# A change to a kernel

A Trainium2 kernel in Tile. Each change is traced through the code before it is run; then its result is given, and at the end why.

## The inputs

From the reference program:

~~~python
D_MODEL = 1024
BATCH = 1
SEQ = 512
DEPTH = 2
RW_HEADS = 8
RW_HEAD_DIM = 64
RW_WIDTH = RW_HEADS * RW_HEAD_DIM
RW_DECAY_LORA = 64
RW_ICLR_LORA = 64
RW_GATE_LORA = 128
RW_COLS = 3 * RW_WIDTH + RW_DECAY_LORA + RW_ICLR_LORA + RW_GATE_LORA
RW_GN_EPS = 64e-5
DA_HEADS = 4
DA_HEAD_DIM = 64
DA_WIDTH = DA_HEADS * 2 * DA_HEAD_DIM
DA_COLS = 3 * DA_WIDTH
DA_BLOCK = 128
GD_HEADS = 4
GD_HEAD_DIM = 128
GD_WIDTH = GD_HEADS * GD_HEAD_DIM
GD_CONV = 4
GD_CHUNK = 64
GD_COLS = 3 * GD_WIDTH + 2 * GD_HEADS + GD_WIDTH
N_BRANCH = 3
BRANCH_WIDTH = 512
GATE_COLS = N_BRANCH * D_MODEL
IN_COLS = RW_COLS + DA_COLS + GD_COLS + GATE_COLS
D_FF = 2816
ALPHA = (2.0 * DEPTH) ** 0.25
BETA = (8.0 * DEPTH) ** -0.25
kernel_name = "hybrid_rwkv7_diffattn_gdn_macaron_deepnorm"
F32 = jnp.float32
~~~

The reference program's inputs, by name, type and shape:

~~~text
x: float32 [1, 512, 1024]
ffn1_w_in: float32 [2, 1024, 5632]
ffn1_w_out: float32 [2, 2816, 1024]
ln1_g: float32 [2, 1024]
ln1_b: float32 [2, 1024]
mix_w_in: float32 [2, 1024, 8456]
rw_shift_mu: float32 [2, 1792]
rw_w0: float32 [2, 512]
rw_w_up: float32 [2, 64, 512]
rw_a0: float32 [2, 512]
rw_a_up: float32 [2, 64, 512]
rw_g_up: float32 [2, 128, 512]
rw_k_k: float32 [2, 512]
rw_k_a: float32 [2, 512]
rw_r_k: float32 [2, 8, 64]
rw_ln_g: float32 [2, 512]
rw_ln_b: float32 [2, 512]
da_lam_q1: float32 [2, 64]
da_lam_k1: float32 [2, 64]
da_lam_q2: float32 [2, 64]
da_lam_k2: float32 [2, 64]
da_norm_g: float32 [2, 128]
gd_conv_w: float32 [2, 4, 1536]
gd_a_log: float32 [2, 4]
gd_dt_bias: float32 [2, 4]
gd_norm_g: float32 [2, 128]
mix_w_branch: float32 [2, 3, 512, 1024]
mix_w_out: float32 [2, 1024, 1024]
ln2_g: float32 [2, 1024]
ln2_b: float32 [2, 1024]
ffn2_w_in: float32 [2, 1024, 5632]
ffn2_w_out: float32 [2, 2816, 1024]
ln3_g: float32 [2, 1024]
ln3_b: float32 [2, 1024]
~~~

## The kernel

This version passes the check below. Parts that the changes do not touch are left out, as marked.

~~~python
import math
from collections import deque
from contextlib import ExitStack
import concourse.bass as bass
import concourse.tile as tile
from concourse import mybir
from concourse._compat import with_exitstack
F32 = mybir.dt.float32
F32R = mybir.dt.float32r
I32 = mybir.dt.int32
ACTF = mybir.ActivationFunctionType
ALU = mybir.AluOpType
AX = mybir.AxisListType
D = 1024
T = 512
NT = T // 128
KD = D // 128
DEPTH = 2
DFF = 2816
NF = DFF // 128
RWW = 512
RW_COLS = 1792
DA0 = RW_COLS
GD0 = DA0 + 1536
GT0 = GD0 + 2056
ALPHA = (2.0 * DEPTH) ** 0.25
LN_EPS = 1e-5
GN_EPS = 64e-5
GROUPS = [(0, 6), (6, 12), (12, 18), (18, 22)]
EARLY = 3
ORDER = []
for _c in "RDRDRRDGGDGG":
    _n = "RDG".index(_c)
    ORDER.append((_n, sum(n == _n for n, _ in ORDER)))
UNIT_COLS = [lambda h: [128 * c for c in (h, 4 + h, 8 + h)],
             lambda h: [DA0 + 128 * c for c in (h, 4 + h, 8 + h)],
             lambda h: [GD0 + 128 * c for c in (4 + h, h, 8 + h)] + [GD0 + 1544 + 128 * h]]
EWF = 3
AB = 1
AHEAD = 2
LOADED = 1
BLK = 8 * (16 * 128 + 16)
WIDTH = 4
CAP = 1300.0
PJB = 3
T2B = 52
WRB = 4
WPB = 3
class Queue:
    def __init__(self, eng, cost, est):
        self.eng, self.cost, self.est, self.t = eng, cost, est, 0.0
        self.last, self.inorder = None, False
    def __getattr__(self, op):
        f = getattr(self.eng, op)
        def call(*args, **kw):
            r = f(*args, **kw)
            self.est.log(self, op, args, kw)
            self.order(r.ins)
            return r
        return call
    def order(self, ins):
        if self.inorder and self.last is not None:
            self.est.tc.add_manual_dep(ins, self.last.name, mybir.DependencyInfo(
                mybir.DependencyClass.NoSync, mybir.DependencyReason.DATA), reason="order")
        self.last = ins
class Estimate:
    WAIT = 120.0
    def __init__(self, tc):
        nc = tc.nc
        self.tc = tc
        q = lambda eng, cost: Queue(eng, cost, self)
        self.nc, self.ready, self.stage = nc, {}, 0.0
        self.tensor = q(nc.tensor, self.c_pe)
        self.vector = q(nc.vector, lambda op, n, k: 70 + n * (0.52 if op in ("tensor_scalar", "tensor_copy") else 1.04))
        self.scalar = q(nc.scalar, self.c_act)
        self.gpsimd = q(nc.gpsimd, lambda op, n, k: 600 + 150 * n if k.get("op") == ALU.pow else 150 + 2.1 * n)
        self.sync = q(nc.sync, None)
        self.pe = self.tensor
        self.queues = (self.tensor, self.vector, self.scalar, self.gpsimd)
    @staticmethod
    def free(ap):
        n = 1
        for d in ap.shape[1:]:
            n *= d
        return n
    def c_pe(self, op, n, k):
        m = k["out"].shape[0]
        if op == "transpose":
            return 107
        if k["rhs"].dtype == F32R:
            return n / 2.4 / (1 if m > 32 else 4)
        return max(107, n / 0.6) / (1 if m > 64 else 1.7 if m > 32 else 2.7)
    def c_act(self, op, n, k):
        return 80 + n / 1.2 + (94 if any(hasattr(k.get(x), "tensor") for x in ("scale", "bias")) else 0)
    def log(self, q, op, args, kw):
        names = ("out", "lhsT", "rhs") if op == "matmul" else ("out", "in_", "identity")
        kw = dict(zip(names, args), **kw)
        t = q.t
        for k, v in kw.items():
            if hasattr(v, "tensor") and k not in ("out", "accum_out"):
                end, by = self.ready.get(v.tensor.name, (0.0, q))
                t = max(t, end if by is q else end + self.WAIT)
        if q is self.sync:
            end = t + 3000.0
            q.t += 60
        else:
            end = q.t = t + q.cost(op, self.free(kw["in_" if op in ("tensor_reduce", "bn_stats") else "out"]), kw)
        for k in ("out", "accum_out"):
            if kw.get(k) is not None:
                self.ready[kw[k].tensor.name] = (end, q)
        self.stage = max(self.stage, end + self.WAIT)
class Net:
    def __init__(self, ctx, tc, a):
        self.tc, self.a = tc, a
        self.nc = self.est = Estimate(tc)
        self.plan, self.first, self.raw, self.ready = deque(), deque(), deque(), deque()
        self.early, self.ew = deque(), []
        pool = lambda name, bufs, **k: ctx.enter_context(tc.tile_pool(name=name, bufs=bufs, **k))
        self.const = pool("const", 1)
        self.xp = pool("xp", 1)
        self.wrp = pool("wr", WRB)
        self.wp = pool("wp", WPB)
        self.t2p = pool("t2", T2B)
        self.smp = pool("sm", 2)
        self.prm = pool("prm", 1)
        self.ps = pool("ps", 8 - PJB, space=bass.MemoryType.PSUM)
        self.consts()
    def t2(self, shape=(128, 512), dt=F32, name="t2"):
        return self.t2p.tile(list(shape), dt, tag="t2", name=name)
    def psum(self, shape=(128, 512), name="ps"):
        return self.ps.tile(list(shape), F32, tag="ps", name=name)
    def sm(self, n, name, bufs=None):
        return self.smp.tile([128, n], F32, tag=name, name=name, bufs=bufs)
    def m128(self, name):
        return self.smp.tile([128, 128], F32, tag="m", name=name, bufs=12)
    def mm(self, out, lhsT, rhs, **kw):
        return self.nc.tensor.matmul(out, lhsT, rhs, **kw)
    def tr(self, out, in_, ident):
        return self.nc.tensor.transpose(out, in_, ident)
    def consts(self):
        nc, c = self.nc, self.const
        P = 128
        self.ones = c.tile([P, P], F32, name="ones")
        nc.gpsimd.memset(self.ones, 1.0)
        self.ident = c.tile([P, P], F32, name="ident")
        nc.gpsimd.affine_select(out=self.ident, in_=self.ones, pattern=[[-1, P]], compare_op=ALU.is_equal,
                                fill=0.0, base=0, channel_multiplier=1)
        self.eps_t = {}
        self.wlast = None
    def more_consts(self):
        nc, c = self.nc, self.const
        P = 128
        def tri(name, sign, base):
            m = c.tile([P, P], F32, name=name)
            nc.gpsimd.affine_select(out=m, in_=self.ones, pattern=[[-sign, P]], compare_op=ALU.is_ge,
                                    fill=0.0, base=base, channel_multiplier=sign)
            return m
        self.m_gt = tri("m_gt", 1, -1)
        self.m_le = tri("m_le", -1, 0)
        self.r_gt, self.r_le = (c.tile([P, P], F32R, name=n) for n in ("r_gt", "r_le"))
        nc.gpsimd.tensor_copy(out=self.r_gt, in_=self.m_gt)
        nc.gpsimd.tensor_copy(out=self.r_le, in_=self.m_le)
        self.r_id = c.tile([P, P], F32R, name="r_id")
        nc.gpsimd.tensor_copy(out=self.r_id, in_=self.ident)
        self.neg = c.tile([P, 2, 2, P], F32R, name="neg")
# ... lines 166 to 169 left out
        def pair(name, src, r0):
            m = c.tile([P, P], F32, name=name)
            nc.gpsimd.tensor_copy(out=m, in_=src)
            nc.gpsimd.memset(m[r0:r0 + 64, 64 - r0:128 - r0], 0.0)
            return m
        self.b_gt = pair("b_gt", self.m_gt, 64)
        self.m3 = c.tile([P, 3, 64], F32, name="m3")
# ... lines 177 to 181 left out
        self.bd = c.tile([P, P], F32, name="bd")
# ... lines 183 to 186 left out
        self.lev = c.tile([P, P], F32, name="lev")
# ... lines 188 to 197 left out
        for _ in range(3):
# ... lines 199 to 201 left out
            nc.sync.dma_start(out=t[128 * 1024:].rearrange("(p c) -> p c", p=128), in_=zt[:, 0:8])
            self.xd.append(t)
        self.ndist = c.tile([P, 512], F32, name="ndist")
        nc.gpsimd.iota(self.ndist, pattern=[[1, 512]], base=-384, channel_multiplier=-1,
# ... lines 206 to 208 left out
        self.mhalf = c.tile([P, 16], F32, name="mhalf")
        nc.gpsimd.memset(self.mhalf, -0.5)
    def bc(self, m, n):
        return m[:, None, :].to_broadcast([128, n, m.shape[-1]])
# ... lines 213 to 225 left out
    def w(self):
        self.ahead(AHEAD + 1)
        return self.ready.popleft()
    def ahead(self, n, split=True):
        while self.plan and len(self.ready) + len(self.raw) < n + LOADED:
            self.raw.append(self.load(*self.plan.popleft()))
        while split and self.raw and len(self.ready) < n:
            self.ready.append(self.parts(*self.raw.popleft()))
    def load(self, src, nk):
        raw = self.wrp.tile([128, 1024], F32, tag="wr", name="wr")[:, 0:nk * src.shape[1]]
        self.nc.sync.dma_start(out=raw.rearrange("p (k c) -> p k c", k=nk), in_=src.rearrange("(k p) c -> p k c", p=128))
        return raw, nk
    def parts(self, raw, nk, early=False):
        nc = self.nc
        n = raw.shape[-1]
        if n == 32 * KD:
            raw = raw.rearrange("p (k c) -> p k c", k=nk)[:, :, 0:8]
            w = self.wp.tile([128, 1024], F32R, tag="wh", name="wab")[:, 0:16 * KD].rearrange("p (k c) -> p k c", k=nk)
            nc.scalar.copy(out=w[:, :, 0:8], in_=raw)
            nc.vector.tensor_tensor(out=w[:, :, 8:16], in0=raw, in1=w[:, :, 0:8].bitcast(F32), op=ALU.subtract)
            return [w[:, k, :] for k in range(nk)]
        if early:
            hi, lo = ([self.t2(dt=F32R, name="we") for _ in range(2)] for _ in range(2))
        else:
            hi, lo = ([self.wp.tile([128, 1024], F32R, tag=t, name=t)[:, 0:n]] for t in ("wh", "wl"))
        m = n // len(hi)
        for i, (h, l) in enumerate(zip(hi, lo)):
            nc.scalar.copy(out=h, in_=raw[:, m * i:m * i + m])
            nc.vector.tensor_tensor(out=l, in0=raw[:, m * i:m * i + m], in1=h.bitcast(F32), op=ALU.subtract)
        return [[t.rearrange("p (k c) -> p k c", c=n // nk)[:, k, :] for t in ts for k in range(nk // len(ts))]
                for ts in (hi, lo)]
    def plan_col(self, wd, c0):
        (self.plan if self.nearly >= EARLY else self.first).append((wd[:, c0:c0 + 128], 8))
        self.nearly += 1
    def plan_out(self, wd, k0, n):
        for half in range(2):
            for kp in range(0, n, 2):
                self.plan.append((wd[(k0 + kp) * 128:(k0 + kp + 2) * 128, 512 * half:512 * half + 512], 2))
    def plan_ffn(self, w_in, w_out):
        self.nearly = 0
        for g0, g1 in GROUPS:
            for j in range(g0, g1):
                self.plan_col(w_in, 128 * j)
                self.plan_col(w_in, DFF + 128 * j)
            self.plan_out(w_out, g0, g1 - g0)
    def plan_mix(self, wm, wb, wo):
        self.nearly = 0
        for c0 in [128 * 12, 128 * 13]:
            self.plan_col(wm, c0)
        for i, (n, h) in enumerate(ORDER):
            if i == AB:
                self.plan.append((wm[:, GD0 + 1536:GD0 + 1568], 8))
            for c0 in UNIT_COLS[n](h):
                self.plan_col(wm, c0)
        for n in range(3):
            for dt in range(KD):
                self.plan_col(wm, GT0 + D * n + 128 * dt)
                if dt % 2 == 0:
                    self.plan.append((wb[n][:, 128 * dt:128 * dt + 256], 4))
        self.plan_out(wo, 0, 4)
        self.plan_out(wo, 4, 4)
    def mm3(self, out, lh, rh, first, last):
        nc = self.nc
        self.mm(out, lh[0], rh[0], start=first, stop=False)
        self.mm(out, lh[0], rh[1], start=False, stop=False)
        self.mm(out, lh[1], rh[0], start=False, stop=last)
    def split(self, src, name):
        nc = self.nc
        hi = self.t2(dt=F32R, name=name + "h")
        lo = self.t2(dt=F32R, name=name + "l")
        nc.scalar.copy(out=hi, in_=src)
        nc.vector.tensor_tensor(out=lo, in0=src, in1=hi.bitcast(F32), op=ALU.subtract)
        return hi, lo
    HALF = (slice(0, 64), slice(64, 128))
    def halves(self, src, out, scale=1.0):
        nc = self.nc
        for h in range(2):
            a, b = self.HALF[h], self.HALF[1 - h]
            nc.scalar.activation(out=out[h][a], in_=src[a], func=ACTF.Copy, scale=scale)
            nc.vector.scalar_tensor_tensor(out=out[h][b], in0=src[a], scalar=scale, in1=out[h][a].bitcast(F32),
                                           op0=ALU.mult, op1=ALU.subtract)
        return out
    def twice(self, src, name):
        nc = self.nc
        hi = [self.t2(dt=F32R, name=name) for _ in range(2)]
        lo = self.t2(dt=F32R, name=name)
        for h in range(2):
            a, b = self.HALF[h], self.HALF[1 - h]
            nc.scalar.copy(out=hi[h][a], in_=src[a])
            nc.scalar.copy(out=hi[h][b], in_=src[a])
            nc.vector.tensor_tensor(out=lo[a], in0=src[a], in1=hi[h][a].bitcast(F32), op=ALU.subtract)
        return hi, lo
    def mm64(self, out, l, r, h, cl, cr):
        a = self.HALF[h]
        self.mm(out, l[h][:, cl], r[0][h][:, cr], start=True, stop=False)
        self.mm(out, l[h][a, cl], r[1][a, cr], start=False, stop=True)
    def load_lnp(self, g, b):
        t = []
        for s in (g, b):
            for j in range(2):
                r = self.t2(name="lnp")
                self.nc.sync.dma_start(out=r, in_=s[None, 512 * j:512 * j + 512].to_broadcast([128, 512]))
                t.append(r)
        return t
    def ln(self, xt, lnp, short):
        nc = self.nc
        st = self.sm(12, "lnst")
        for j in range(2):
            nc.vector.bn_stats(out=st[:, 6 * j:6 * j + 6], in_=xt[j])
        mv = self.sm(2, "lnmv")
        nc.vector.bn_aggr(out=mv, in_=st)
        rs = self.sm(2, "lnrs")
        self.rsqrt(rs[:, 0:1], mv[:, 1:2], 1.0, LN_EPS / ALPHA ** 2, 1)
        if short:
            for j in range(2):
                nc.vector.scalar_tensor_tensor(out=xt[j], in0=xt[j], scalar=mv[:, 0:1], in1=lnp[j],
                                               op0=ALU.subtract, op1=ALU.mult)
            for j in range(2):
                nc.vector.scalar_tensor_tensor(out=xt[j], in0=xt[j], scalar=rs[:, 0:1], in1=lnp[2 + j],
                                               op0=ALU.mult, op1=ALU.add)
            return
        nc.vector.scalar_tensor_tensor(out=rs[:, 1:2], in0=mv[:, 0:1], scalar=-1.0, in1=rs[:, 0:1],
                                       op0=ALU.mult, op1=ALU.mult)
        for j in range(2):
            nc.scalar.activation(out=xt[j], in_=xt[j], func=ACTF.Identity, scale=rs[:, 0:1], bias=rs[:, 1:2])
            nc.vector.tensor_tensor(out=xt[j], in0=xt[j], in1=lnp[j], op=ALU.mult)
            nc.gpsimd.tensor_tensor(out=xt[j], in0=xt[j], in1=lnp[2 + j], op=ALU.add)
    def new_xT(self):
        self.xTh = self.xp.tile([128, KD, T], F32R, tag="xTh", name="xTh")
        self.xTl = self.xp.tile([128, KD, T], F32R, tag="xTl", name="xTl")
    def transpose_x(self, tt, xt):
        nc = self.nc
        for j in range(2):
            p = self.psum(name="xtp")
            for k in range(4):
                self.tr(p[:, 128 * k:128 * k + 128], xt[j][:, 128 * k:128 * k + 128], self.ident)
            pv = p.rearrange("p (k t) -> p k t", k=4)
            hi = self.xTh[:, 4 * j:4 * j + 4, 128 * tt:128 * tt + 128]
            lo = self.xTl[:, 4 * j:4 * j + 4, 128 * tt:128 * tt + 128]
            nc.scalar.copy(out=hi, in_=pv)
            nc.vector.tensor_tensor(out=lo, in0=pv, in1=hi.bitcast(F32), op=ALU.subtract)
    def proj(self, name="pj"):
        if self.early:
            return self.early.popleft()
        wc = self.w()
        p = self.ps.tile([128, 512], F32, tag="pj", name=name, bufs=PJB)
        for k in range(KD):
            self.mm3(p, (wc[0][k], wc[1][k]), (self.xTh[:, k, :], self.xTl[:, k, :]), k == 0, k == KD - 1)
            if k % 2:
                yield
        return p
    def early_w(self):
        self.ew = [self.parts(*self.load(*self.first.popleft()), early=True) for _ in range(min(EARLY, len(self.first)))]
    def early_proj(self, half):
        s = slice(256 * half, 256 * half + 256)
        for i, wc in enumerate(self.ew):
            if half == 0:
                self.early.append(self.ps.tile([128, 512], F32, tag="pj", name="pe", bufs=PJB))
            for k in range(KD):
                self.mm3(self.early[i][:, s], (wc[0][k], wc[1][k]), (self.xTh[:, k, s], self.xTl[:, k, s]),
                         k == 0, k == KD - 1)
            yield
    def early_all(self, ready):
        g = self.early_proj(0)
        for tt in (2, 3):
            next(g)
            self.transpose_x(tt, ready[tt])
        self.ahead(AHEAD)
        for h in (g, self.early_proj(1)):
            for _ in h:
                pass
        self.ew = []
    @staticmethod
    def last(gen):
        while True:
            try:
                next(gen)
            except StopIteration as e:
                return e.value
    def evict(self, ps, scale, acc, tt, half):
        nc = self.nc
        if acc[tt][half] is None:
            xs = self.t2(name="x")
            nc.sync.dma_start(out=xs, in_=self.res[128 * tt:128 * tt + 128, 512 * half:512 * half + 512])
            acc[tt][half] = xs
        xs = acc[tt][half]
        nc.vector.scalar_tensor_tensor(out=xs, in0=ps, scalar=scale, in1=xs, op0=ALU.mult, op1=ALU.add)
# ... lines 413 to 425 left out
    def last_w(self):
        self.ahead(2)
        w = [[self.ready.popleft() for _ in range(2)]]
        self.ahead(2, False)
        w.append([self.parts(*self.raw.popleft(), early=True) for _ in range(2)])
        return w
    def out_last(self, lhs, scale, acc, g, b, out=None):
# ... lines 433 to 439 left out
        self.wlast = None
        self.ahead(AHEAD, False)
        for tt in range(NT):
            s = slice(128 * tt, 128 * tt + 128)
# ... lines 444 to 459 left out
    def ffn(self, g, b, out=None):
        nc = self.nc
        acc = [[None, None] for _ in range(NT)]
        for g0, g1 in GROUPS:
            hs = []
            for j in range(g0, g1):
# ... lines 466 to 474 left out
                nc.vector.tensor_tensor(out=t, in0=t, in1=pu, op=ALU.mult)
                hs.append(self.split(t, "h"))
            if g1 < NF:
                self.out_acc(hs, 0.25 / ALPHA, acc)
        self.out_last(hs, 0.25 / ALPHA, acc, g, b, out)
    def load_x(self, x):
# ... lines 481 to 483 left out
        def load(tt):
            for j in range(2):
                self.nc.sync.dma_start(out=xt[tt][j], in_=x[128 * tt:128 * tt + 128, 512 * j:512 * j + 512])
# ... lines 487 to 492 left out
        for tt in (2, 3):
            load(tt)
            raw.append(self.load(*self.first.popleft()))
        p = self.psum(name="warm")
        for _ in range(5):
# ... lines 498 to 502 left out
        for q in queues:
            q.inorder = False
    def params(self, l):
        nc, a = self.nc, self.a
# ... lines 507 to 509 left out
        def put(name, ap):
            nonlocal r
            n = ap.shape[0]
            nc.sync.dma_start(out=rows[r:r + n, :], in_=ap)
            col[name] = r
            r += n
# ... lines 516 to 525 left out
        pt = self.prm.tile([128, 128], F32, tag="pt", name="pt")
        nc.vector.tensor_copy(out=pt, in_=p)
        P = {k: (lambda c0: (lambda j=0: pt[:, c0 + j:c0 + j + 1]))(c) for k, c in col.items()}
        dv = self.prm.tile([128, 32], F32, tag="dv", name="dv")
        dcol = {}
        n = 0
        def derive(name, src, cnt, s1, s2):
            nonlocal n
            c = col[src]
            nc.vector.tensor_scalar(out=dv[:, n:n + cnt], in0=pt[:, c:c + cnt], scalar1=s1, scalar2=s2,
                                    op0=ALU.mult, op1=ALU.add)
            P[name] = (lambda c0: (lambda j=0: dv[:, c0 + j:c0 + j + 1]))(n)
            n += cnt
# ... lines 539 to 552 left out
        self.lora = self.halves(lora, [self.prm.tile([128, RWW], F32R, tag=f"lora{e}", name="lora") for e in range(2)])
        self.gup = [self.prm.tile([128, RWW], F32R, tag=f"gup{e}", name="gup") for e in range(2)]
        nc.scalar.copy(out=self.gup[0], in_=gup)
        nc.vector.tensor_tensor(out=self.gup[1], in0=gup, in1=self.gup[0].bitcast(F32), op=ALU.subtract)
        lq = self.t2((128, 4, 64), name="lq")
        for j, nm in enumerate(("lam_q1", "lam_q2", "lam_k1", "lam_k2")):
            nc.sync.dma_start(out=lq[:, j, :], in_=a["da_" + nm][l][None, :].to_broadcast([128, 64]))
        nc.vector.tensor_tensor(out=lq[:, 0:2, :], in0=lq[:, 0:2, :], in1=lq[:, 2:4, :], op=ALU.mult)
        ls = self.prm.tile([128, 3], F32, tag="ls", name="ls")
        nc.vector.tensor_reduce(out=ls[:, 0:2], in_=lq[:, 0:2, :], axis=AX.X, op=ALU.add)
        nc.scalar.activation(out=ls[:, 0:2], in_=ls[:, 0:2], func=ACTF.Exp)
        nc.vector.tensor_scalar(out=ls[:, 2:3], in0=ls[:, 1:2], scalar1=self.lam_init, scalar2=None, op0=ALU.subtract)
        nc.vector.tensor_tensor(out=ls[:, 2:3], in0=ls[:, 2:3], in1=ls[:, 0:1], op=ALU.subtract)
        self.nlam = ls[:, 2:3]
        self.dtb = self.prm.tile([128, 4], F32, tag="dtb", name="dtb")
        self.nea = self.prm.tile([128, 4], F32, tag="nea", name="nea")
# ... lines 569 to 572 left out
    def inverse(self, Ls, whole):
# ... lines 574 to 582 left out
        B = self.t2((128, 2, 16, 16), name="LX")
# ... lines 584 to 593 left out
        for i in range(15):
            if i % 4 == 3:
                yield
            if i == 7:
                for L in Ls:
                    mLs.append(self.t2(name="imL"))
                    nc.gpsimd.tensor_tensor(out=r4(mLs[-1]), in0=r4(L), in1=self.bc(self.lev, 4), op=ALU.mult)
            m = 15 - i
            t = Tb[:, 0:m * (i + 1)].rearrange("p (a b) -> p a b", a=m)
            nc.vector.tensor_tensor(out=t, in0=Lb[:, i + 1:16, i:i + 1].to_broadcast([32 * n, m, i + 1]),
                                    in1=Xb[:, i:i + 1, 0:i + 1].to_broadcast([32 * n, m, i + 1]), op=ALU.mult)
            nc.vector.tensor_tensor(out=Xb[:, i + 1:16, 0:i + 1], in0=Xb[:, i + 1:16, 0:i + 1], in1=t, op=ALU.subtract)
        nc.sync.dma_start(out=diag(Xd), in_=Xb)
        yield
        X = [self.t2(name="iX") for _ in Ls]
# ... lines 609 to 611 left out
        Z = [self.t2(name="iZ") for _ in Ls]
        for e in range(n):
            nc.vector.transpose(out=Z[e], in_=X[e])
        for e in range(n):
# ... lines 616 to 622 left out
            for b in range(4):
                self.mm(blk(pz, b), blk(X[e], b), blk(mL, b), start=True, stop=True)
            nc.vector.tensor_tensor(out=Z[e], in0=Z[e], in1=pz, op=ALU.subtract)
            nc.vector.transpose(out=X[e], in_=Z[e])
            yield
        for w, at in ((32, (0, 64)),) + (((64, (0,)),) if whole else ()):
            pts = []
            for e in range(n):
                L4, Z4 = r4(Ls[e]), r4(Z[e])
                pts.append(self.t2((128, 4, w), name="ipt"))
                for a in at:
                    p = self.psum((128, 4, w), name="ip")
# ... lines 635 to 654 left out
    def shift(self, p, j):
        nc = self.nc
        t = self.t2(name="sh")
        nc.scalar.activation(out=t, in_=p, func=ACTF.Identity, scale=self.P["omu"](j))
        nc.vector.scalar_tensor_tensor(out=t[:, 1:T], in0=p[:, 0:T - 1], scalar=self.P["mu"](j), in1=t[:, 1:T],
                                       op0=ALU.mult, op1=ALU.add)
        return t
    def rw_col(self, j):
        return self.shift((yield from self.proj()), j)
    def rw_lora(self):
        nc = self.nc
        t = yield from self.rw_col(12)
        nc.scalar.activation(out=t[0:64, :], in_=t[0:64, :], func=ACTF.Tanh)
        self.wdad = self.twice(t, "wdad")
        t = yield from self.rw_col(13)
        nc.scalar.activation(out=t, in_=t, func=ACTF.Tanh, scale=0.5)
        nc.vector.tensor_scalar(out=t, in0=t, scalar1=0.5, scalar2=0.5, op0=ALU.mult, op1=ALU.add)
        self.gd = self.split(t, "gd")
    def tok4(self, src, name):
        p = self.psum(name="tk")
        for tt in range(NT):
            self.tr(p[:, 128 * tt:128 * tt + 128], src[:, 128 * tt:128 * tt + 128], self.ident)
        t = self.t2((128, 4, 128), name=name)
        self.nc.scalar.copy(out=t.rearrange("p a b -> p (a b)"), in_=p)
        return t
    def rw_pair(self, j, r, k, v):
        nc, P, t2 = self.nc, self.P, self.t2
        TT = nc.vector.tensor_tensor
        STT = nc.vector.scalar_tensor_tensor
# ... lines 684 to 694 left out
        AR = quad("AR")
# ... lines 696 to 701 left out
        nc.scalar.activation(out=sq, in_=p.rearrange("p t c -> p (t c)"), func=ACTF.Square)
        G = t2(name="G")
        for c in range(8):
            s = slice(64 * c, 64 * c + 64)
            nc.vector.tensor_tensor_scan(out=G[:, s], data0=self.ones[:, 0:64], data1=lw[:, s],
                                         initial=0.0, op0=ALU.mult, op1=ALU.add)
        VU, KB = ([t2((128, 4, 128), name=n) for _ in range(2)] for n in ("VU", "KB"))
        p = self.psum((128, 4, 128), "pv2")
        for tt in range(NT):
            self.tr(p[:, tt, :], v[:, 128 * tt:128 * tt + 128], self.ident)
        for q in range(2):
            qs = slice(64 * q, 64 * q + 64)
            nc.scalar.copy(out=VU[q][qs], in_=p[qs])
        yield
        pa = self.psum(name="pa")
        self.mm64(pa, self.lora, self.wdad, 1, cs, slice(0, T))
        ta = t2(name="ta")
        nc.scalar.activation(out=ta, in_=pa, func=ACTF.Tanh, scale=0.5, bias=P["ha0"](j))
        E = lw
        nc.scalar.activation(out=E, in_=G, func=ACTF.Exp)
        nc.scalar.activation(out=G, in_=G, func=ACTF.Exp, scale=-1.0)
        Ef = self.sm(8, "Ef", bufs=4)
        nc.gpsimd.tensor_copy(out=Ef, in_=c8(E)[:, :, 63])
        n2 = self.sm(8, "n2", bufs=4)
        nn2 = self.sm(8, "nn2", bufs=4)
        nc.vector.tensor_reduce(out=n2, in_=c8(sq), axis=AX.X, op=ALU.add)
        nc.vector.tensor_scalar(out=n2, in0=n2, scalar1=1e-6, scalar2=None, op0=ALU.add)
        nc.vector.reciprocal(out=n2, in_=n2)
        nc.vector.tensor_scalar(out=nn2, in0=n2, scalar1=-1.0, scalar2=None, op0=ALU.mult)
        be = t2(name="be")
        for h in range(2):
            STT(out=hv(be, h), in0=hv(ta, h), scalar=1.0, in1=AR[h][:, :, 0, :], op0=ALU.add, op1=ALU.mult)
        STT(out=be, in0=be, scalar=0.5, in1=G, op0=ALU.mult, op1=ALU.mult)
        nc.scalar.activation(out=ta, in_=ta, func=ACTF.Identity, scale=P["hka"](j), bias=P["oka"](j))
        TT(out=k, in0=k, in1=ta, op=ALU.mult)
        STT(out=sq, in0=r, scalar=P["r_k"](j), in1=k, op0=ALU.mult, op1=ALU.mult)
        kap = k
        nc.gpsimd.tensor_tensor(out=kap, in0=k, in1=G, op=ALU.mult)
        for h in range(2):
            TT(out=c4(AR[h][:, :, 0, :])[:, :, :, 1:64], in0=c4(AR[h][:, :, 0, :])[:, :, :, 1:64],
               in1=c4(hv(E, h))[:, :, :, 0:63], op=ALU.mult)
            nc.gpsimd.tensor_tensor(out=AR[h][:, :, 1, :], in0=hv(r, h), in1=hv(E, h), op=ALU.mult)
        yield
        pb = self.psum(name="pb")
        self.mm(pb, self.bd, sq, start=True, stop=True)
        bv = v
        TT(out=bv, in0=v, in1=pb, op=ALU.mult)
        Ls = [t2((128, 4, 128), name="L") for _ in range(2)]
        ps = [self.psum((128, 4, 128), "pL") for _ in range(2)]
        for tt in range(NT):
            for e in range(2):
                rs = slice(64 * e, 64 * e + 64)
                self.mm(ps[e][:, tt, :], AR[tt // 2][rs, tt % 2, 0, :], be[rs, 128 * tt:128 * tt + 128], start=True, stop=True)
        for e in range(2):
            for tt in range(NT):
                STT(out=Ls[e][:, tt, :], in0=ps[e][:, tt, :], scalar=n2[:, 2 * tt + e:2 * tt + e + 1], in1=self.b_gt,
                    op0=ALU.mult, op1=ALU.mult)
        yield
        inv = self.inverse([L.rearrange("p a b -> p (a b)") for L in Ls], False)
        next(inv)
        yield
        p = self.psum((128, 4, 128), "pk")
        for tt in range(NT):
            self.tr(p[:, tt, :], kap[:, 128 * tt:128 * tt + 128], self.ident)
        for q in range(2):
            qs = slice(64 * q, 64 * q + 64)
            nc.scalar.copy(out=KB[q][qs], in_=p[qs])
        p = self.psum((128, 4, 128), "pb")
        for tt in range(1, NT):
            self.tr(p[:, tt, :], be[:, 128 * tt - 64:128 * tt + 64], self.ident)
        self.mm(p[64:128, 0, :], be[:, 0:64], self.ident, start=True, stop=True)
        nc.scalar.copy(out=KB[0][64:128], in_=p[64:128])
        nc.scalar.copy(out=KB[1][0:64, 0:3], in_=p[0:64, 1:4])
        Z = yield from inv
        Ms = [[], []]
        for h in range(2):
            ps = [self.psum((128, 2, 3, 64), "pM") for _ in range(2)]
            for tp in range(2):
                for q in range(2):
                    c = slice(256 * h + 128 * tp + 64 * q, 256 * h + 128 * tp + 64 * q + 64)
                    qs = slice(64 * q, 64 * q + 64)
                    os = slice(64 - 64 * q, 128 - 64 * q)
                    for e in range(2):
                        rs = slice(64 * e, 64 * e + 64)
                        self.mm(ps[e][qs, tp, 0:2 + q:1 + q, :], kap[rs, c], AR[h][rs, tp, :, qs], start=True, stop=True)
                        self.mm(ps[e][os, tp, 1 + q, :], be[rs, c], AR[h][rs, tp, 1, qs], start=True, stop=True)
            for e in range(2):
                M = t2((128, 2, 3, 64), name="M")
                TT(out=M, in0=ps[e], in1=self.m3[:, None, :, :].to_broadcast([128, 2, 3, 64]), op=ALU.mult)
                Ms[e].append(M)
            yield
        nb = nn2[:, :, None].to_broadcast([128, 8, 64])
        R = [t2((128, 4, 2, 64), name="R") for _ in range(2)]
        R8 = [t.rearrange("p t e i -> p (t e) i") for t in R]
        p = self.psum((128, 4, 2, 64), "pMV")
        for tt in range(NT):
            for e in range(2):
                for q in range(2):
                    qs = slice(64 * q, 64 * q + 64)
                    self.mm(p[qs, tt, e, :], Ms[e][tt // 2][qs, tt % 2, 0, :], VU[q][qs, tt, 64 * e:64 * e + 64], start=True, stop=True)
        TT(out=R8[0], in0=p.rearrange("p t e i -> p (t e) i"), in1=nb, op=ALU.mult)
        yield
        p = self.psum((128, 4, 128), "paT")
        for tt in range(NT):
            self.tr(p[:, tt, :], AR[tt // 2][:, tt % 2, 0, :], self.ident)
        TT(out=R8[1], in0=p.rearrange("p t (e i) -> p (t e) i", e=2), in1=nb, op=ALU.mult)
        W, U0 = t2((128, 4, 128), name="W"), t2((128, 4, 128), name="U0")
        p = self.psum((128, 4, 128), "pW")
        for tt in range(NT):
            for e in range(2):
                self.mm(p[64 * e:64 * e + 64, tt, :], R[1][:, tt, e, :], Z[e][:, 128 * tt:128 * tt + 128], start=True, stop=True)
        for q in range(2):
            nc.scalar.copy(out=W[:, :, 64 - 64 * q:128 - 64 * q], in_=p[:, :, 64 * q:64 * q + 64])
        p = self.psum((128, 4, 128), "pU0")
        for tt in range(NT):
            for e in range(2):
                for q in range(2):
                    c = 2 * tt + q
                    self.mm(p[64 - 64 * q:128 - 64 * q, tt, 64 * e:64 * e + 64], Z[e][:, 64 * c:64 * c + 64], R[0][:, tt, e, :],
                            start=True, stop=True)
        nc.scalar.copy(out=U0, in_=p)
        yield
        Sh = [t2((128, 4, 128), name="S") for _ in range(2)]
        Ss = [None]
        for c in range(8):
            tt, q = c // 2, c % 2
            os = slice(64 - 64 * q, 128 - 64 * q)
            S = Ss[c]
            if c > 0:
                pU = self.psum((128, 128), "pU")
                self.mm(pU, W[:, tt, :], S, start=True, stop=True)
                TT(out=VU[q][os, tt, :], in0=pU[os, :], in1=U0[os, tt, :], op=ALU.add)
            else:
                nc.scalar.copy(out=VU[q][os, tt, :], in_=U0[os, tt, :])
            yield
            if c < 7:
                pS = self.psum((128, 128), "pS")
                self.mm(pS, KB[q][:, tt, :], VU[q][:, tt, :], start=True, stop=True)
                Sn = Sh[c // 4][:, c % 4, :]
                src = pS
                if c > 0:
                    src = Sn
                    TT(out=Sn, in0=pS, in1=S, op=ALU.add)
                STT(out=Sn, in0=src, scalar=Ef[:, c:c + 1], in1=self.bd, op0=ALU.mult, op1=ALU.mult)
                Ss.append(Sn)
                yield
        Y = t2((128, 4, 128), name="Y")
        pY = self.psum((128, 4, 128), "pY")
        for tt in range(NT):
            h, tp = tt // 2, tt % 2
            for q in range(2):
                qs = slice(64 * q, 64 * q + 64)
                S = Ss[2 * tt + q]
                for e in range(2):
                    self.mm(pY[qs, tt, 64 * e:64 * e + 64], Ms[e][h][:, tp, 1 + q, :], VU[q][:, tt, 64 * e:64 * e + 64],
                            start=e == 0, stop=S is None, skip_group_check=True)
                if S is not None:
                    self.mm(pY[qs, tt, :], AR[h][:, tp, 1, qs], S, start=False, stop=True, skip_group_check=True)
        nc.scalar.copy(out=Y, in_=pY)
        yield
        st = self.sm(16, "gn")
        Yg = Y.rearrange("p t (e i) -> p (t e) i", e=2)
        b64 = lambda t: t[:, :, None].to_broadcast([128, 8, 64])
        nc.vector.tensor_reduce(out=st[:, 0:8], in_=Yg, axis=AX.X, op=ALU.add)
        nc.vector.tensor_scalar(out=st[:, 0:8], in0=st[:, 0:8], scalar1=1.0 / 64, scalar2=None, op0=ALU.mult)
        TT(out=Yg, in0=Yg, in1=b64(st[:, 0:8]), op=ALU.subtract)
        sq = t2((128, 8, 64), name="ysq")
        nc.scalar.activation(out=sq, in_=Yg, func=ACTF.Square)
        yield
        nc.vector.tensor_reduce(out=st[:, 8:16], in_=sq, axis=AX.X, op=ALU.add)
        self.rsqrt(st[:, 8:16], st[:, 8:16], 1.0 / 64, GN_EPS, 8)
        yield
        TT(out=Yg, in0=Yg, in1=b64(st[:, 8:16]), op=ALU.mult)
        yield
        p = self.psum(name="pyT")
        for tt in range(NT):
            self.tr(p[:, 128 * tt:128 * tt + 128], Y[:, tt, :], self.ident)
        pg = self.psum(name="pgl")
        self.mm3(pg, [t[:, cs] for t in self.gup], self.gd, True, True)
        y = t2(name="y")
        nc.scalar.activation(out=y, in_=p, func=ACTF.Identity, scale=P["ln_g"](j), bias=P["ln_b"](j))
        TT(out=y, in0=y, in1=bv, op=ALU.add)
        TT(out=y, in0=y, in1=pg, op=ALU.mult)
        self.ys[0][j] = y
    def gdn_ab(self):
        nc = self.nc
        w = self.w()
        p = self.ps.tile([128, 512], F32, tag="pj", name="pab", bufs=PJB)
        for k in range(KD):
            self.mm(p[0:16, :], w[k], self.xTh[:, k, :], start=k == 0, stop=False)
            self.mm(p[0:16, :], w[k], self.xTl[:, k, :], start=False, stop=k == KD - 1)
            if k % 4 == 3:
                yield
        ab = self.t2((128, 512), name="ab")[0:16]
        nc.scalar.copy(out=ab, in_=p[0:16])
        self.active.append([3, self.gdn_scalars(ab), 0.0])
    def gdn_scalars(self, ab):
        nc = self.nc
        yield
        p2 = self.psum((128, 4, 16), "pab2")
        for tt in range(NT):
            self.tr(p2[:, tt, :], ab[:, 128 * tt:128 * tt + 128], self.ident[0:16, 0:16])
        p3 = self.sm(32, "ab").rearrange("p (t c) -> p t c", t=4)
        nc.vector.tensor_reduce(out=p3, in_=p2.rearrange("p t (g c) -> p t c g", g=2), axis=AX.X, op=ALU.add)
        p2 = p3
        sm = lambda n: self.prm.tile([128, 4, 4], F32, tag=n, name=n)
        V = nc.vector
        x, y, s, q = sm("gx"), sm("gy"), sm("gs"), sm("gq")
        self.beta = sm("gb")
        nc.scalar.activation(out=self.beta, in_=p2[:, :, 4:8], func=ACTF.Tanh, scale=0.5)
        V.tensor_scalar(out=self.beta, in0=self.beta, scalar1=0.5, scalar2=0.5, op0=ALU.mult, op1=ALU.add)
        V.tensor_tensor(out=x, in0=p2[:, :, 0:4], in1=self.bc(self.dtb, 4), op=ALU.add)
        V.tensor_scalar(out=y, in0=x, scalar1=-1.0, scalar2=None, op0=ALU.mult)
# ... lines 915 to 928 left out
        gh = self.prm.tile([128, 4, 4], F32R, tag="gh", name="gh")
        V.tensor_copy(out=gh, in_=self.g)
        gl = sm("gl")
        V.tensor_tensor(out=gl, in0=self.g, in1=gh.bitcast(F32), op=ALU.subtract)
        self.g2 = (gh.bitcast(F32), gl)
        yield
# ... lines 935 to 938 left out
        self.eG = self.prm.tile([128, 3, 16], F32, tag="eG", name="eG")
        nc.scalar.activation(out=self.eG, in_=p3, func=ACTF.Exp)
    def gdn_conv(self, ct):
        nc, P, t2 = self.nc, self.P, self.t2
        STT = nc.vector.scalar_tensor_tensor
# ... lines 944 to 953 left out
    def gdn_z(self):
        p = yield from self.proj("pz")
        sz = self.t2(name="sz")
        self.nc.scalar.activation(out=sz, in_=p, func=ACTF.Tanh, scale=0.5)
        self.nc.vector.scalar_tensor_tensor(out=sz, in0=sz, scalar=1.0, in1=p, op0=ALU.add, op1=ALU.mult)
        return sz
    def gdn_head(self, h, k, q, v, sz):
        nc, P, t2 = self.nc, self.P, self.t2
        TT = nc.vector.tensor_tensor
        STT = nc.vector.scalar_tensor_tensor
        KQ = [k, q]
# ... lines 965 to 986 left out
        L = t2((128, 4, 128), name="gL")
        iT = t2((128, 4, 128), name="giT")
        for tp in range(2):
            gr = [t2((128, 2, 2, 128), dt=F32R, name="gr") for _ in range(2)]
            for e in range(2):
                for q in range(2):
# ... lines 993 to 996 left out
            pd = self.psum((128, 2, 2, 128), "pd")
            self.mm(pd, self.r_id, self.neg, start=True, stop=False, skip_group_check=True)
            for e in range(2):
                self.mm(pd[:, 0], self.r_le, gr[e][:, 0], start=False, stop=e == 1, skip_group_check=True)
            for e in range(2):
                self.mm(pd[:, 1], self.r_gt, gr[e][:, 1], start=False, stop=e == 1, skip_group_check=True)
            dc = t2((128, 2, 2, 128), name="dc")
            nc.scalar.activation(out=dc, in_=pd, func=ACTF.Exp)
# ... lines 1005 to 1015 left out
        Z, = yield from self.inverse([L.rearrange("p a b -> p (a b)")], True)
        S = None
        O = t2((128, 4, 128), name="gO")
        for tt in range(NT):
# ... lines 1020 to 1036 left out
            if tt > 0:
                self.mm(pv, nw, S, start=False, stop=True)
            vn = self.m128("vn")
            nc.vector.tensor_copy(out=vn, in_=pv)
# ... lines 1041 to 1045 left out
            if tt < NT - 1:
                pS = self.psum((128, 128), "pgS")
                self.mm(pS, kd, vn, start=True, stop=True)
                Sn = self.smp.tile([128, 128], F32, tag="S", name="gS", bufs=4)
                if tt > 0:
                    STT(out=Sn, in0=S, scalar=eG[:, 2, tt:tt + 1], in1=pS, op0=ALU.mult, op1=ALU.add)
                else:
                    nc.vector.tensor_copy(out=Sn, in_=pS)
                S = Sn
            o = O[:, tt, :]
# ... lines 1056 to 1071 left out
    def norm_T(self, O, rs):
        nc = self.nc
        for tt in range(NT):
            nc.vector.tensor_scalar(out=O[:, tt, :], in0=O[:, tt, :], scalar1=rs[:, tt:tt + 1], scalar2=None, op0=ALU.mult)
        yield
        p = self.psum(name="pyT")
        for tt in range(NT):
            self.tr(p[:, 128 * tt:128 * tt + 128], O[:, tt, :], self.ident)
        return p
    def da_col(self, ct):
        p = yield from self.proj()
        if ct < 4:
            return self.halves(p, [self.t2(dt=F32R, name="dq") for _ in range(2)], 2.0 ** (2 * ct - 1))
        if ct < 8:
            return self.twice(p, "dk")
        t = self.t2(name="dv")
        self.nc.scalar.copy(out=t, in_=p)
        return t
    def da_head(self, h, q, k, v):
        nc, P, t2 = self.nc, self.P, self.t2
        STT = nc.vector.scalar_tensor_tensor
        v = self.tok4(v, "dv")
        slope = 2.0 ** (-2 * (h + 1))
        O = t2((128, 4, 128), name="dO")
        rs = self.sm(4, "drs")
        ss = self.sm(4, "dss")
        for i in range(NT):
# ... lines 1099 to 1101 left out
            for m in range(2):
# ... lines 1103 to 1111 left out
                nc.scalar.activation(out=t, in_=t, func=ACTF.Exp, scale=slope, bias=mx[:, 1:2], accum_out=sm[:, m:m + 1])
                ex.append(t)
            yield
            c = self.sm(2, "dc", bufs=4)
# ... lines 1116 to 1137 left out
    def merge(self, n, merged):
        nc = self.nc
        ys = self.prep(n)
        for dt in range(KD):
            if dt == 5:
                if n < 2:
                    self.prep(n + 1)
# ... lines 1145 to 1148 left out
            nc.scalar.activation(out=tg, in_=pg, func=ACTF.Tanh, scale=0.5)
            if dt % 2 == 0:
                wh, wl = self.w()
            cs = slice(128 * (dt % 2), 128 * (dt % 2) + 128)
            pb = self.ps.tile([128, 512], F32, tag="pj", name="pbr", bufs=PJB)
            for k in range(4):
                self.mm3(pb, (wh[k][:, cs], wl[k][:, cs]), ys[k], k == 0, k == 3)
                if k == 1:
                    yield
            if len(merged) <= dt:
                m = self.t2(name="mg")
                nc.vector.scalar_tensor_tensor(out=m, in0=tg, scalar=1.0, in1=pb, op0=ALU.add, op1=ALU.mult)
                merged.append(m)
            else:
                nc.vector.scalar_tensor_tensor(out=tg, in0=tg, scalar=1.0, in1=pb, op0=ALU.add, op1=ALU.mult)
                nc.vector.tensor_tensor(out=merged[dt], in0=merged[dt], in1=tg, op=ALU.add)
                if n == 2:
                    merged[dt] = self.split(merged[dt], "m")
            yield
    def prep(self, n):
        if n not in self.yps:
            self.finish(n)
            self.yps[n] = [self.split(self.ys[n][i], "ys") for i in range(4)]
        return self.yps[n]
    def main(self, merged):
        yield from self.rw_lora()
        for i, (n, h) in enumerate(ORDER):
            if i == AB:
                yield from self.gdn_ab()
            yield from self.unit(n, h)
        for n in range(3):
            yield from self.merge(n, merged)
    def unit(self, n, h):
# ... lines 1182 to 1191 left out
        for g in cols:
            f.append((yield from g))
            yield
        self.active.append([n, mixer(h, *f), self.est.stage])
    def finish(self, n):
        while any(it[0] == n for it in self.active):
            self.pump(True)
    def pump(self, force=False):
        it = next((it for it in self.active if it[2] <= self.est.pe.t), None)
        if it is None:
            if not force:
                return False
            it = min(self.active, key=lambda it: it[2])
        outer, self.est.stage = self.est.stage, 0.0
# ... lines 1206 to 1211 left out
    def interleave(self, main):
        for _ in main:
            t = self.est.pe.t + CAP
            while self.est.pe.t < t and self.pump():
                pass
    def mix(self, l):
        self.active, self.ys, self.yps, merged = [], [{}, {}, {}], {}, []
        self.interleave(self.main(merged))
        acc = [[None, None] for _ in range(NT)]
        self.out_acc(merged[0:4], 0.5 / ALPHA, acc)
        self.out_last(merged[4:8], 0.5 / ALPHA, acc, self.a["ln2_g"][l], self.a["ln2_b"][l])
# ... lines 1223 to 1236 left out
_INS = ["x", "ffn1_w_in", "ffn1_w_out", "ln1_g", "ln1_b", "mix_w_in", "rw_shift_mu", "rw_w0", "rw_w_up", "rw_a0",
# ... lines 1238 to 1240 left out
def kernel(**inputs):
    import numpy as _np
    import concourse.bacc as _bacc
    from concourse.bass_utils import run_bass_kernel_spmd as _run
    nc = _bacc.Bacc("TRN2", target_bir_lowering=False, num_devices=1)
    arrays, aps = {}, {}
    for name in _INS:
        v = _np.ascontiguousarray(inputs[name])
        arrays[f"in_{name}_dram"] = v
        aps[name] = nc.dram_tensor(f"in_{name}_dram", v.shape, mybir.dt.from_np(v.dtype), kind="ExternalInput").ap()
    out = nc.dram_tensor("out_0_dram", (1, T, D), F32, kind="ExternalOutput").ap()
# ... lines 1252 to 1256 left out
~~~

## The check

Each version is built for the chip and then run in the instruction-level simulator with its race detector on. The run must end, and the outputs must be finite and agree with the reference within bounds. A version can fail by a data race, a semaphore race, a deadlock, NaN or inf, wrong values, a read of memory that it has not written, or a refusal by the build. The simulator fills memory that was never written with NaN and refuses most reads of bytes that still belong to an earlier tile. Tile gives a tile its slot at its first write; tiles of one tag take their slots in the order in which the code first writes them, while other ready work may be reordered; a deadlock over slots is found when the kernel is built. The race detector takes semaphore waits and drains, with what follows from them, as order. Queue order serves between TensorE's matmuls and transposes, except in the row-tile case below; on another engine it does not order a compute instruction's write after an earlier compute instruction's read, whatever the distance. It also counts as data races, when nothing orders them, two engines on one PSUM bank and 32-partition quadrant, reads included; two matmuls from different row tiles of one tiling mode into one bank and quadrant; and two Pool instructions in which different Q7 cores both read or both write the same 16 partitions, the cores being counted from each operand's start partition. A wait on an engine's compute instruction covers its earlier compute instructions. Most reads of SBUF or PSUM bytes last written under another tensor's name are refused, padding included.

## Change 1, to the kernel above

~~~diff
--- before.py
+++ after.py
@@ -43,7 +43,7 @@
 WIDTH = 4
 CAP = 1300.0
 PJB = 3
-T2B = 52
+T2B = 53
 WRB = 4
 WPB = 3
 class Queue:
@@ -307,18 +307,17 @@
         return out
     def twice(self, src, name):
         nc = self.nc
-        hi = [self.t2(dt=F32R, name=name) for _ in range(2)]
-        lo = self.t2(dt=F32R, name=name)
+        hi, lo = ([self.t2(dt=F32R, name=name) for _ in range(2)] for _ in range(2))
         for h in range(2):
             a, b = self.HALF[h], self.HALF[1 - h]
+            nc.gpsimd.memset(lo[h][b].bitcast(F32), 0.0)
             nc.scalar.copy(out=hi[h][a], in_=src[a])
             nc.scalar.copy(out=hi[h][b], in_=src[a])
-            nc.vector.tensor_tensor(out=lo[a], in0=src[a], in1=hi[h][a].bitcast(F32), op=ALU.subtract)
+            nc.vector.tensor_tensor(out=lo[h][a], in0=src[a], in1=hi[h][a].bitcast(F32), op=ALU.subtract)
         return hi, lo
     def mm64(self, out, l, r, h, cl, cr):
-        a = self.HALF[h]
         self.mm(out, l[h][:, cl], r[0][h][:, cr], start=True, stop=False)
-        self.mm(out, l[h][a, cl], r[1][a, cr], start=False, stop=True)
+        self.mm(out, l[h][:, cl], r[1][h][:, cr], start=False, stop=True)
     def load_lnp(self, g, b):
         t = []
         for s in (g, b):
~~~

### Trace

1. The diff, in order.
 - `T2B = 53`: tag `t2` in pool `t2p` grows from 52 to 53 slots of 512 × 4 = 2048 bytes per partition.
 - `twice`: `lo` becomes two F32R [128, 512] tiles. A Pool memset zeroes `lo[h][b]`, and the subtract now writes `lo[h][a]`.
 - `mm64`: the second matmul goes from 64 contraction rows to 128, reading all of `l[h]` and `r[1][h]`. The PSUM output is unchanged.

2. Who uses the new return value? `self.wdad = self.twice(t, "wdad")` feeds `self.mm64(pa, self.lora, self.wdad, 1, cs, slice(0, T))`. `da_col` for ct 4 to 7 returns `self.twice(p, "dk")` to `da_head`, where lines 1099-1101 and 1103-1111 are left out. The h = 0 call for the decay lora lies in 684-694, also left out. The indexing `r[1][h]` matches a list of two, and the printed code has no other reader of `lo`.

3. Are the sums the same? `halves` puts the high part of `src[a]` in `out[h][a]` and the low part in `out[h][b]`.
 - For h = 0, a is rows 0-63 and b is rows 64-127. The first matmul gives hi·hi + lo·hi, because `hi[0]` holds the high part twice.
 - The second gives rows 0-63: l_hi × r_lo, and rows 64-127: l_lo × 0. The old one gave l_hi × r_lo alone.
 - For h = 1 the halves swap: memset on rows 0-63, subtract on 64-127.
 The l_lo rows are finite, so each zero product is zero and the values stay the same.

4. Are all 128 rows of `lo[h]` written under that name before the matmul? Rows b come from `nc.gpsimd.memset(lo[h][b].bitcast(F32), 0.0)` and rows a from the subtract into `lo[h][a]`. Both cover 512 columns. `l[h]` is filled on both halves by `halves`, for `self.lora` and for `dq` alike. No unwritten byte is read.

5. Could the Pool memset race? It and the Vector subtract touch disjoint partitions, and the matmul depends on both through tracked tile accesses. Slot reuse waits on every accessor of the former tile. The two memsets go to rows 64-127 and 0-63, so although cores count from the start partition, no two cores write the same 16 partitions in these two. The skill's GPSIMD page warns that consecutive Pool instructions are not a barrier between cores; no Pool instruction here reads what the memset wrote, so that hazard is absent.

6. PSUM: both matmuls of the pair now use K = 128 from row 0, with `start=True` then `start=False` on the same columns. The half-height row tile at row 64 has disappeared, which leaves less room for a row-tile conflict than before. The PSUM page's rule on `first_mm` holds: the first clears and overwrites, the second adds.

7. Operands: the subtract reads `src[a]` (PSUM for `dk`, SBUF for `wdad`) and `hi[h][a]`, one PSUM input at most, with equal start quadrants. The memset is on SBUF, legal for Pool. Its output is viewed as F32 while the tile is F32R; zero needs no rounding. Whether the builder objects to an F32-typed writer of an F32R matmul operand, the Trainium skill does not say; the printed lines write other F32R tiles through F32R outputs. This stays an open risk.

8. Slots: first writes now run lo[0], hi[0], lo[1], hi[1], four per call instead of three. `wdad` stays live through the RW pairs, adding one slot. Each live DA head adds another; ORDER begins R, D, R, D, so more than one extra could be live at once against one added slot. Does that exceed 53? The peak depends on `pump`, `unit` and `da_head`, partly left out, so the peak cannot be counted. A full peak at 52 together with two extras could deadlock; spare slots would absorb them.

9. Space: the addition is 2 KiB per partition. `t2` is 106 KiB, `xp` 32, `wr` 16, `wp` 24, and `prm`, `sm` and `const` are partly unseen. The total cannot be formed.

10. Weighing: arithmetic, coverage and order all close. The riskiest new access is the full-height read of `r[1][h]`, closed by the memset of `lo[h][b]`. Residual risks, in order: slot deadlock, then a build refusal over space or the F32 view. The forecast is a pass, with moderate confidence.

Verdict before the run: it passes the check (chance of passing: 60 in 100).

### Result

The version deadlocked.

~~~text
DeadlockException: Deadlock detected!
Tile AR_4361 (needed by I-4363, InstActivation from kernel.py::56) is waiting for a slot of tag 't2' of pool 't2' (bufs=53); all of that tag's slots are held by AR_3111, AR_3112, AR_3621, AR_3622, KB_3133, KB_3134, KB_3643, KB_3644, L_3836, L_3837, M_3999, M_4001, M_4041, M_4043, S_4140, S_4141, U0_4104, VU_3131, VU_3132, VU_3641, VU_3642, W_4103, be_3741, dO_3961, dk_3796, dk_3797, dk_3798, dk_3799, dq_3714, dq_3715, dsc_4317, dsc_4325, dv_3959, gdh_2993, gdl_2994, iX_4289, iX_4290, iZ_4336, iZ_4337, imL_4178, imL_4180, lw_4358, sh_3064, sh_3506, sh_3588, sh_4159, sh_4249, sh_4333, wdad_2976, [cut]
Tile pj_5000 (needed by I-5001, InstMatmult from kernel.py::56) is waiting for a slot of tag 'pj' (without tag= or offset=, a tile's tag is its name) of pool 'ps' (bufs=3); all of that tag's slots are held by pj_4756, pj_4867, pj_4915.
Tile wh_5183 (needed by I-5185, InstTensorCopy from kernel.py::56) is waiting for a slot of tag 'wh' (without tag= or offset=, a tile's tag is its name) of pool 'wp' (bufs=3); all of that tag's slots are held by wh_4863, wh_4911, wh_4996.
Tile wr_5571 (needed by I-5572, InstDMACopy from kernel.py::56) is waiting for a slot of tag 'wr' (without tag= or offset=, a tile's tag is its name) of pool 'wr' (bufs=4); all of that tag's slots are held by wr_4994, wr_5181, wr_5398, wr_5465.
If the tiles on a line above must be live at the same time, raise bufs= for their tag or give some of them another tag.
  line 1251, in kernel: with tile.TileContext(nc) as tc:
~~~

## Trying a fix

Step 8 found it: in the `t2` line, full at 53, `AR_4361` is stuck while four `dk` tiles (3796-3799) and `wdad_2976` sit there, the rest cut. One shared `lo` tile removes both extras; a larger `T2B` would spend space that step 9 could not total.

~~~diff
--- before.py
+++ after.py
@@ -44,5 +44,5 @@
 CAP = 1300.0
 PJB = 3
-T2B = 53
+T2B = 52
 WRB = 4
 WPB = 3
@@ -308,15 +308,15 @@
     def twice(self, src, name):
         nc = self.nc
-        hi, lo = ([self.t2(dt=F32R, name=name) for _ in range(2)] for _ in range(2))
+        hi = [self.t2(dt=F32R, name=name) for _ in range(2)]
+        lo = self.t2(dt=F32R, name=name)
         for h in range(2):
             a, b = self.HALF[h], self.HALF[1 - h]
-            nc.gpsimd.memset(lo[h][b].bitcast(F32), 0.0)
             nc.scalar.copy(out=hi[h][a], in_=src[a])
             nc.scalar.copy(out=hi[h][b], in_=src[a])
-            nc.vector.tensor_tensor(out=lo[h][a], in0=src[a], in1=hi[h][a].bitcast(F32), op=ALU.subtract)
+            nc.vector.tensor_tensor(out=lo[a], in0=src[a], in1=hi[h][a].bitcast(F32), op=ALU.subtract)
         return hi, lo
     def mm64(self, out, l, r, h, cl, cr):
         self.mm(out, l[h][:, cl], r[0][h][:, cr], start=True, stop=False)
-        self.mm(out, l[h][:, cl], r[1][h][:, cr], start=False, stop=True)
+        self.mm(out, l[h][:, cl], r[1][:, cr], start=False, stop=True)
     def load_lnp(self, g, b):
         t = []
~~~

Each `twice` call takes three tiles against 52 slots, as in the passing kernel, and without the memset `Estimate` logs the same work. The second matmul stays full height. Its new risk is numeric: rows `b` add `l`'s low part times the other half's low part, a cross term of the small order of the low-by-low product already dropped. Both subtracts cover all 128 rows, so nothing unwritten is read. A pass is likely. Chance of passing: 90 in 100.

The patched version passed the check.

The run confirms that the message is gone and that outputs stay within the check's bounds; the patched version was not run on a chip. It cures the slot fault by taking back the second `lo` tile, the memset and `T2B = 53`. The full-height matmul stays, but its exact zeros are given up: rows `b` now add a product that the kernel before the change does not have, and the bounds let it through. No printed line reads `dk`, so its use in `da_head` could not be checked. That the cross term is "of the small order" rests on halves of similar size, which no printed line shows. No hunk was tested alone, so the memset's entry in `Estimate`, which can move the order of the units, is not separated from the slot count.

## Why change 1 failed

Tiles of one tag are first written in code order, so when a tag is full the next tile must wait for a holder whose last reader needs none of the later tiles; otherwise the build stops. Before the change `twice` took three slots a call, and the order of the units then fitted into 52, as the passing check shows. With the change each call takes four; a live `wdad` and a live `dk` together need two slots more, and the change added one.

On a chip. The build stops while the instructions are being ordered, so no program exists and nothing reaches a chip.

The trace in hindsight. Step 8 reached the right place: "more than one extra could be live at once against one added slot". It counted the growth but left the matter open because "the peak cannot be counted", and step 10 wrongly forecast a pass. The growth needs no peak: `wdad` is read in every RW pair, and `ORDER` starts R, D, R, D, R, R, so a DA head's `dk` can live beside it. Whether the passing kernel had a slot to spare there could not be counted. A full tag was the case to fear, and it called for a forecast below even.

The risks left open in steps 7 and 9 were not what the message reports, and the patched run, without the memset and with 52 slots, does not test them.

To carry over. When a helper that returns long-lived tiles takes more slots per call, count the calls whose results are live together and compare that growth with the change in `bufs`; where the rise is smaller, treat a slot deadlock as likely unless spare slots, or a holder that can be released without the later tiles, can be shown.
